# A change to a kernel

A Trainium2 kernel in Tile. Each change is traced through the code before it is run; then its result is given, and at the end why.

## The inputs

From the reference program:

~~~python
D_MODEL = 1024
BATCH = 1
SEQ = 128
DEPTH = 2
DEC_BATCH = 1
DEC_SEQ = 512
PAST_LEN = 256
GRID_W = 64
N_MIXERS = 2
N_NA_LAYERS = (DEPTH + 1) // 2
N_SSM_LAYERS = DEPTH // 2
NA_HEADS = 16
HEAD_DIM = D_MODEL // NA_HEADS
ATTN_SCALE = HEAD_DIM ** -0.5
WIN_R = 8
WIN_C = 16
Q_BLOCK_C = 16
KEY_BLOCK_C = 2 * WIN_C
ATTN_Q_BLOCK = 128
SSM_GROUP = 16
SSM_GROUPS = D_MODEL // SSM_GROUP
SSM_STATE = 64
N_DIR = 2
D_FF = -(-8 * D_MODEL // (3 * 256)) * 256
N_MOD = 6
EPS = 1e-6
kernel_name = "hybrid_natten_s5_diffusion_step"
~~~

The reference program's inputs, by name, type and shape:

~~~text
x_prompt: float32 [1, 128, 1024]
x_sample: float32 [1, 512, 1024]
cache_k: float32 [1, 1, 256, 16, 64]
cache_v: float32 [1, 1, 256, 16, 64]
state_ssm_re: float32 [1, 1, 2, 64, 64]
state_ssm_im: float32 [1, 1, 2, 64, 64]
c: float32 [1, 1024]
c_ctx: float32 [1024]
norm_mix: float32 [2, 1024]
norm_ffn: float32 [2, 1024]
ada_w: float32 [2, 1024, 6144]
ada_b: float32 [2, 6144]
na_w_qkv: float32 [1, 1024, 3072]
na_w_o: float32 [1, 1024, 1024]
na_q_gain: float32 [1, 64]
na_k_gain: float32 [1, 64]
na_rpb: float32 [1, 16, 15, 31]
ssm_lambda_re: float32 [1, 2, 64, 64]
ssm_lambda_im: float32 [1, 2, 64, 64]
ssm_log_step: float32 [1, 2, 64]
ssm_b_re: float32 [1, 2, 64, 64, 16]
ssm_b_im: float32 [1, 2, 64, 64, 16]
ssm_c_re: float32 [1, 2, 64, 16, 64]
ssm_c_im: float32 [1, 2, 64, 16, 64]
ssm_d: float32 [1, 1024]
ssm_w_glu: float32 [1, 1024, 2048]
ffn_w1: float32 [2, 1024, 2816]
ffn_w3: float32 [2, 1024, 2816]
ffn_w2: float32 [2, 2816, 1024]
~~~

## The kernel

This version passes the check below. Parts that the changes do not touch are left out, as marked.

~~~python
import itertools
import math
from contextlib import ExitStack
import numpy as np
import concourse.bass as bass
import concourse.tile as tile
from concourse import mybir
from concourse.masks import make_identity
F32 = mybir.dt.float32
F32R = mybir.dt.float32r
BF16 = mybir.dt.bfloat16
F16 = mybir.dt.float16
I32 = mybir.dt.int32
AF = mybir.ActivationFunctionType
ALU = mybir.AluOpType
AX = mybir.AxisListType
PSUM = bass.MemoryType.PSUM
DRAM = bass.MemoryType.DRAM
P = 128
D = 1024
KT = D // P
NTOK = 640
HALF = 320
NCTX = 128
HEADS = 16
HD = 64
NPAIR = HEADS // 2
PAST = 256
DFF = 2816
FT = DFF // P
EPS = 1e-6
NEG = -1.0e30
GROUPS = 64
GC = 16
TC = 8
GT = P // GC
NST = 64
NCOL = 81
WROW = 82
NPW = 9
LC = 16
LL = 64
MAGIC = 12582912.0
INV2PI = 1.0 / (2.0 * math.pi)
PI_A = 6.28125
PI_B = float(np.float32(np.uint32(int(np.float32(2 * math.pi - 6.28125).view(np.uint32)) & 0xFFFFF000).view(np.float32)))
PI_C = float(np.float32(2 * math.pi - PI_A - PI_B))
# ... lines 48 to 50 left out
FF_CHUNKS = (8, 8, 6)
BW = 2 * 648 + 16
NP = 96
SH, SC, GA = 0, 1, 2
KEY0 = (0, 64, 192, 256)
VT = {-1: (0,), 0: (1, 2), 1: (5, 6), 2: (6, 7), 3: (3, 4)}
BTYPE = (0, 1, 1, 2)
JOB = 40
def tail_order(n, tail=4):
    r = [(m, h) for m in range(n - tail) for h in range(2)]
    return r + [(m, h) for h in range(2) for m in range(n - tail, n)]
def head_order(n, head=2):
    return [(m, h) for h in range(2) for m in range(head)] + [(m, h) for m in range(head, n) for h in range(2)]
def psplit(ap):
    v = ap.rearrange("p (t j) -> p t j", j=LC + LL)
    return ((0, v[:, :, 0:LC]), (1, v[:, :, LC:]))
class Kernel:
    def __init__(self, tc, a, o, dbg=None, stop=None):
        self.tc, self.nc, self.a, self.o, self.dbg, self.stop = tc, tc.nc, a, o, dbg or {}, stop
    def load_w(self, src, nk):
        nc = self.nc
        raw = self.wraw.tile([P, KT, P], F32, tag="wraw", name="wraw")
        nc.sync.dma_start(raw[:, :nk, :], src)
        pool, tag = self.wsets[self.wi % len(self.wsets)]
        self.wi += 1
        wh = pool.tile([P, KT, P], F32R, tag="wh" + tag, name="wh")
        wl = pool.tile([P, KT, P], F32R, tag="wl" + tag, name="wl")
        nc.scalar.activation(wh[:, :nk, :], raw[:, :nk, :], AF.Copy)
        nc.vector.tensor_tensor(wl[:, :nk, :], raw[:, :nk, :], wh[:, :nk, :], op=ALU.subtract)
        return wh, wl
    def wpool(self, es, name, raw, sets):
        self.wraw = es.enter_context(self.tc.tile_pool(name=name + "r", bufs=raw, side="right", reuse_waits="tile"))
        p = es.enter_context(self.tc.tile_pool(name=name, bufs=1, side="right", reuse_waits="tile"))
        self.wsets = [(p, f"{name}{i}") for i in range(sets)]
        self.wi = 0
    def htiles(self, raw=False):
        tiles = [[self.hp.tile([P, 4 * 648], F32R, tag=tag, name=tag) for _ in range(2)] for tag in ("hh", "hl")]
        parts = [[t[k // 4][:, (k % 4) * 648 : (k % 4) * 648 + NTOK] for k in range(KT)] for t in tiles]
        return (parts, tiles) if raw else parts
    def btiles(self, n):
        parts = []
        for _ in range(2):
            t = [self.bp.tile([P, BW], F32R, tag="b", name="bt") for _ in range((n + 1) // 2)]
            parts.append([t[k // 2][:, (k % 2) * 648 : (k % 2) * 648 + NTOK] for k in range(n)])
        return parts
    def linear(self, ps, w, h, nk, c0, ks=None):
        for k in range(nk) if ks is None else ks:
            for i, (x, y) in enumerate(((0, 0), (0, 1), (1, 0))):
                self.nc.tensor.matmul(
                    ps, w[x][:, k, :], h[y][k][:, c0 : c0 + HALF],
                    start=(k == 0 and i == 0), stop=(k == nk - 1 and i == 2),
                )
    def bank(self, name):
        self.bi = (self.bi + 1) % len(self.banks)
        return self.banks[self.bi].tile([P, HALF], F32, tag="mm", name=name)
    def rstd(self, out, ms, dim):
        nc = self.nc
        t = self.npool.tile([P, HALF], F32, tag="rs", name="rs", bufs=1)
        nc.scalar.activation(out, ms, AF.Abs_reciprocal_sqrt, bias=self.eps, scale=1.0 / dim)
        nc.scalar.activation(t, out, AF.Square)
        nc.vector.scalar_tensor_tensor(t, ms, dim * EPS, t, op0=ALU.add, op1=ALU.mult)
        nc.vector.tensor_scalar(t, t, -0.5 / dim, 1.5, op0=ALU.mult, op1=ALU.add)
        nc.vector.tensor_tensor(out, t, out, op=ALU.mult)
    def later(self, which, ft, layer=1):
        with self.tc.issue_after(self.mark.ins):
            self.ada(layer, which, (ft,))
    def ada(self, layer, which, fts):
        nc = self.nc
        for ft in fts:
            raw = self.adap.tile([P, D], F32, tag="adaw", name="adaw")
            nc.sync.dma_start(raw, self.a["ada"][layer, which * KT + ft])
            for cond in range(2):
                junk = self.adap.tile([P, D], BF16, tag="adaj", name="adaj", bufs=1)
# ... lines 124 to 130 left out
            if which in (1, 4):
                gn = self.normg[:, layer, which // 3, ft : ft + 1]
                nc.vector.tensor_scalar(dst, src, b, 1.0, op0=ALU.add, op1=ALU.add)
                nc.vector.tensor_scalar(dst, dst, gn, None, op0=ALU.mult)
            else:
                nc.vector.tensor_scalar(dst, src, b, None, op0=ALU.add)
    def modcol(self, layer, which, ft, cond):
        return self.mod[:, layer, which, ft, cond : cond + 1]
    def sumsq_add(self, half, m):
        nc = self.nc
        x = self.x[:, m, half * HALF : (half + 1) * HALF]
        if m == 0:
            nc.scalar.activation(self.acc[half], x, AF.Square)
            return
        s = self.npool.tile([P, HALF], F32, tag="xr", name="sq", bufs=4)
        nc.scalar.activation(s, x, AF.Square)
        if m < KT - 1:
            nc.vector.tensor_tensor(self.acc[half], self.acc[half], s, op=ALU.add)
        else:
            ms = self.aux.tile([P, HALF], F32, tag="aux", name="ms")
# ... lines 151 to 154 left out
    def modulate(self, x, rs, layer, sub, k, segs):
        nc = self.nc
        t = self.npool.tile([P, HALF], F32, tag="xr", name="xr", bufs=4)
        nc.vector.tensor_tensor(t, x, rs, op=ALU.mult)
        for c, ti in segs(t):
            nc.vector.tensor_scalar(
                ti, ti, self.modcol(layer, 3 * sub + SC, k, c), self.modcol(layer, 3 * sub + SH, k, c),
                op0=ALU.mult, op1=ALU.add,
            )
        return t
    def split(self, hi, lo, x):
        self.nc.scalar.activation(hi, x, AF.Copy)
        self.mark = self.nc.vector.tensor_tensor(lo, x, hi, op=ALU.subtract)
    def residual(self, x, m, c0, ps, gate_which, layer):
        nc = self.nc
        xs = x[:, m, c0 : c0 + HALF]
        for (c, xi), (_, pi) in zip(psplit(xs), psplit(ps)):
            nc.vector.scalar_tensor_tensor(xi, pi, self.modcol(layer, gate_which, m, c), xi, op0=ALU.mult, op1=ALU.add)
    def move(self, dst, src):
        self.nc.sync.dma_start(dst.bitcast(F32), src.bitcast(F32))
    def dump(self, name, ap):
        if name in self.dbg:
            self.nc.sync.dma_start(self.dbg[name], ap)
    def run(self):
        tc, nc, a = self.tc, self.nc, self.a
        with ExitStack() as es:
            pool = lambda name, bufs=1, **kw: es.enter_context(tc.tile_pool(name=name, bufs=bufs, **kw))
            cp = pool("const")
            self.dp = pool("dp", space=DRAM)
            self.xp, self.hp = pool("xp"), pool("hp", 2)
            self.ident = cp.tile([P, P], F32, name="ident")
            make_identity(nc, self.ident)
            self.ones = cp.tile([P, P], F32, name="ones")
            nc.gpsimd.memset(self.ones, 1.0)
            self.eps = cp.tile([P, 1], F32, name="eps")
            nc.gpsimd.memset(self.eps, EPS)
            self.halfpi = cp.tile([P, 1], F32, name="halfpi")
            nc.gpsimd.memset(self.halfpi, math.pi / 2)
            x0 = self.xp.tile([P, KT, NTOK], F32, tag="x", name="x0")
            self.cs = cp.tile([P, 2, D], F32, name="cs")
            self.adab = cp.tile([P, 2, 6, KT], F32, name="adab")
            nc.sync.dma_start(self.adab, a["ada_b"])
            self.normg = cp.tile([P, 2, 2, KT], F32, name="normg")
            nc.sync.dma_start(self.normg, a["norms"])
            self.macc = cp.tile([P, 2, 6, KT, 2], F32, name="macc")
            self.mod = cp.tile([P, 2, 6, KT, 2], F32, name="mod")
            self.lt = cp.tile([P, 7, GROUPS], F32, name="lt")
            self.e16 = cp.tile([P, 2, GROUPS], F32, name="e16")
            self.bi, self.rs = 0, [None, None]
            with ExitStack() as l0:
                right = lambda name, bufs, l=l0: l.enter_context(tc.tile_pool(name=name, bufs=bufs, side="right", reuse_waits="tile"))
                psum = lambda name, bufs: l0.enter_context(tc.tile_pool(name=name, bufs=bufs, space=PSUM))
                self.wpool(l0, "w0", 2, 4)
                self.mm = psum("mm", 2)
                with ExitStack() as l1:
                    self.adap = right("adap", 2, l1)
                    self.attention_layer(x0)
                self.adap = right("adapf", 1)
                self.accp, self.bp = pool("accp", 2, reuse_waits="tile"), pool("bp", 8, reuse_waits="tile")
                self.npool = right("npool", 2)
                self.prep = ExitStack()
                self.sp = right("sp", 1, self.prep)
                self.banks = [psum("mmf", 4)] * 4 + [self.mm] * 2
                self.aux = psum("auxf", 2)
                self.attention_out()
                if self.stop == "attn":
                    return
                self.bg = self.ssm_prep()
                self.ffn(0)
            self.dump("x2", self.x)
            if self.stop == "ffn0":
                return
            with ExitStack() as l1:
                right = lambda name, bufs: l1.enter_context(tc.tile_pool(name=name, bufs=bufs, side="right", reuse_waits="tile"))
                self.wraw = right("w1r", 2)
                self.ssm_layer()
                self.adap, self.npool = right("adap1", 2), right("npool1", 2)
                p = right("w1", 1)
                self.wsets = [(p, f"w1{i}") for i in range(6)]
                self.wi = 0
                psum = lambda name, bufs: l1.enter_context(tc.tile_pool(name=name, bufs=bufs, space=PSUM))
                self.banks = [psum("mmg", 6)] * 6
                self.aux = psum("auxg", 2)
                self.glu()
                self.dump("x3", self.x)
                if self.stop == "ssm":
                    return
                self.bg = iter(())
                self.ffn(1)
    def attention_layer(self, x0):
        tc, nc, a = self.tc, self.nc, self.a
        with ExitStack() as es:
            pool = lambda name, bufs=1, **kw: es.enter_context(tc.tile_pool(name=name, bufs=bufs, **kw))
            self.psS = pool("psS", 3, space=PSUM)
            self.psT = pool("psT", 2, space=PSUM)
            self.aux = pool("aux", 1, space=PSUM)
            self.ap = pool("ap", 2)
            self.gain = self.ap.tile([P, P], F32, name="gain", bufs=1)
            self.gcol = self.ap.tile([P, 2], F32, name="gcol", bufs=1)
            self.mhalf = self.ap.tile([P, 8], F32, name="mhalf", bufs=1)
            nc.gpsimd.memset(self.mhalf, -0.5)
            self.h = self.htiles()
            jobs = [("qk", 0), ("v", 0), ("qk", 1)]
            for c in range(1, NPAIR // 2):
                jobs += [("qk", 2 * c), ("v", c), ("qk", 2 * c + 1)]
            self.jobs = iter(jobs)
            self.jw, self.jqk, self.jv = [], {}, {}
            self.start(x0)
            ot = self.xp.tile([P, NPAIR, NTOK], F32, tag="x", name="ot")
            fill = itertools.chain(self.projections(len(jobs) - 1), self.out_start(ot))
            ada = iter([(wh, ft) for ft in range(KT) for wh in (GA, 4, 3)])
            units = [(hp, b, j) for hp in range(NPAIR) for b in range(-1, 4) for j in range(2)]
            n = len(units)
            goal = [0]
            for i in range(n):
                goal.append(goal[-1] + ((5, 7)[i // 10 % 2] if i < n - 10 else 2))
            at, st = -JOB, {}
            self.turned = []
            with tc.manual_schedule(engines={nc.tensor.engine}):
                for i in range(-3, n + 1):
                    to = (-24, -12, 0)[i + 3] if i < 0 else goal[min(i + 1, len(goal) - 1)]
                    if i + 3 < n:
                        st[i + 3] = self.scores(*units[i + 3])
                    if i > 0 and units[i - 1][2]:
                        self.turn(st[i - 1], ot)
                        if i % 10 == 0:
                            self.turned.append(i // 10 - 1)
                    half = at + (to - at) // 2
                    while at < half:
                        next(fill, None)
                        at += 1
                    if 0 <= i + 1 < n:
                        self.weigh(st[i + 1])
                    while at < to:
                        next(fill, None)
                        at += 1
                    if 0 <= i < n:
                        self.values(st[i], st.get(i - 1))
                    if i >= 0 and i % 10 in (1, 4, 7):
                        w = next(ada, None)
                        if w:
                            self.later(*w, 0)
                    if i == 1:
                        with tc.high_priority(offset=-4000):
                            self.ssm_lambda(self.ap)
                for _ in fill:
                    pass
                self.out_split(ot)
            self.dump("ot", ot)
    def start(self, x0):
        nc, a = self.nc, self.a
        h = self.h
        ct = self.ap.tile([P, KT, 2], F32, name="condt", bufs=1)
        nc.sync.dma_start(ct, a["cond_t"])
        cr = self.ap.tile([1, 2 * D], F32, tag="vp", name="condr", bufs=3)
        nc.sync.dma_start(cr, a["cond"])
        for k in range(0, KT, 2):
            nc.sync.dma_start(x0[:, k : k + 2, :], a["x_old"][:, k : k + 2, :])
        nc.sync.dma_start(self.gain, a["kgain"].broadcast_to([P, P]))
        nc.sync.dma_start(self.gcol, a["qkgain"])
        nc.gpsimd.tensor_scalar(self.gcol[:, 0:1], self.gcol[:, 0:1], HD**-0.5, None, op0=ALU.mult)
        nc.scalar.activation(ct, ct, AF.Silu)
        for i in range(4):
            ps = self.psT.tile([P, 512], F32, tag="pt", name="csps")
            nc.tensor.matmul(ps, self.ones[0:1, :], cr[:, i * 512 : (i + 1) * 512], start=True, stop=True)
            nc.scalar.activation(self.cs.rearrange("p c d -> p (c d)")[:, i * 512 : (i + 1) * 512], ps, AF.Silu)
        ms = [self.psS.tile([P, 512], F32, tag="s", name="ms") for _ in range(2)]
        for k in range(KT):
            sq = self.ap.tile([P, 2, NTOK], F32, tag="qkl", name="sq0")[:, 0, :]
            nc.scalar.activation(sq, x0[:, k, :], AF.Square)
            for i in range(2):
                nc.tensor.matmul(ms[i][:, :HALF], self.ones, sq[:, i * HALF : (i + 1) * HALF], start=(k == 0), stop=(k == KT - 1))
        self.ada(0, SC, range(2))
        sh = [self.mm.tile([P, 512], F32, tag="mm", name="shps") for _ in range(2)]
        for k in range(KT):
            raw = self.ap.tile([P, D], F32, tag="vp", name="adas", bufs=3)
            nc.sync.dma_start(raw, a["ada_sh"][k])
            for i in range(2):
                nc.tensor.matmul(sh[i][:2, :], ct[:, k, :], raw[:, i * 512 : (i + 1) * 512], start=(k == 0), stop=(k == KT - 1))
        self.fetch()
        row = self.ap.tile([P, 2, 512], F32, tag="qkl", name="shrow")[:2]
        tp = self.psT.tile([P, 512], F32, tag="pt", name="shT")
# ... lines 337 to 344 left out
        rs = self.ap.tile([P, 2, NTOK], F32, tag="qkh", name="rs0")
# ... lines 346 to 356 left out
        self.jqk[0] = [self.ap.tile([P, 2, NTOK], F32R, tag=tag, name=tag) for tag in ("qkh", "qkl")]
        ps = [self.mm.tile([P, 512], F32, tag="mm", name="qkps") for _ in range(2)]
        ps += [self.psS.tile([P, 512], F32, tag="s", name="qkps") for _ in range(3)]
# ... lines 360 to 371 left out
        for t in range(5):
            self.qk_store(n.pop(0), t, 1, 0)
            if t < 3:
                n.append(self.qk_norm(ps[t + 2][:, :256], 1))
    def fetch(self):
        job = next(self.jobs, None)
        if job is None:
            return
        src = self.a["w_qk" if job[0] == "qk" else "w_v"][job[1]]
        w = [self.load_w(src[i], KT) for i in range(2)]
        v = lambda ap: ap.rearrange("p a b -> p (a b)").rearrange("p (k n) -> p k n", n=256)
        self.jw.append((job, [[v(w[i][part]) for i in range(2)] for part in range(2)]))
    def token_matmuls(self, ps, t, w, k):
        for i, (x, y) in enumerate(((0, 0), (0, 1), (1, 0))):
            self.nc.tensor.matmul(
                ps, self.h[x][k][:, t * P : (t + 1) * P], w[y][k // 4][:, k % 4, :],
                start=(k == 0 and i == 0), stop=(k == KT - 1 and i == 2),
            )
    def projections(self, n):
        late = []
        for _ in range(n):
            self.fetch()
            (kind, i), w = self.jw.pop(0)
            if kind == "qk":
                self.jqk[i] = [self.ap.tile([P, 2, NTOK], F32R, tag=tag, name=tag) for tag in ("qkh", "qkl")]
            else:
                for pr in range(2):
                    self.jv[2 * i + pr] = self.ap.tile([P, 3, 10, P], BF16, tag="vp", name="vp", bufs=3)
            for t0, n in ((0, 2), (2, 2), (4, 1)):
                ps = self.mm.tile([P, 512], F32, tag="mm", name="qkps")
                for t in range(t0, t0 + n):
                    for k in range(KT):
                        self.token_matmuls(ps[:, (t - t0) * 256 : (t - t0 + 1) * 256], t, w, k)
                        yield
                    if late:
                        self.qk_store(*late.pop())
                if kind == "qk":
                    late.append((self.qk_norm(ps[:, : n * 256], n), t0, n, i))
                else:
                    self.v_split(i, ps[:, : n * 256].rearrange("p (t h d) -> p t h d", h=2, d=P), t0, n)
            if kind == "v":
                for pr in range(2):
                    self.v_rest(2 * i + pr)
        for _ in range(8):
            yield
        self.qk_store(*late.pop())
    def qk_norm(self, ps, n):
        nc = self.nc
        v = lambda ap: ap.rearrange("p (t d) -> p t d", d=HD)
        g = 4 * n
        w = g * HD
        sq = self.ap.tile([P, 512], F32, tag="nn", name="sqn", bufs=2)[:, :w]
        nc.scalar.activation(sq, ps, AF.Square)
        ss = self.ap.tile([P, 8], F32, tag="ss", name="ss", bufs=4)[:, :g]
        nc.vector.tensor_reduce(ss, v(sq), axis=AX.X, op=ALU.add)
        nc.gpsimd.tensor_scalar(ss, ss, 1.0 / HD, EPS, op0=ALU.mult, op1=ALU.add)
        nc.gpsimd.tensor_tensor(ss, ss, self.mhalf[:, :g], op=ALU.pow)
        y = self.ap.tile([P, 512], F32, tag="yn", name="yn", bufs=2)[:, :w]
        nc.vector.tensor_tensor(v(y), v(ps), ss.unsqueeze(2).broadcast_to([P, g, HD]), op=ALU.mult)
        return y
    def qk_store(self, y, t0, n, hp):
        nc = self.nc
        if t0 == 0:
            kn = self.ap.tile([P, P], F32, tag="kn", name="kn", bufs=1)
            nc.gpsimd.tensor_tensor(kn, y[:, P : 2 * P], self.gain, op=ALU.mult)
            nc.sync.dma_start(self.o["new_k"][:, hp * P : (hp + 1) * P], kn)
        tq = self.psT.tile([P, 512], F32, tag="pt", name="tq")
        for i in range(2):
            for t in range(n):
                nc.tensor.transpose(tq[:, (i * n + t) * P : (i * n + t + 1) * P], y[:, (2 * t + i) * P : (2 * t + i + 1) * P], self.ident)
        for i in range(2):
            hi, lo = (d[:, i, t0 * P : (t0 + n) * P] for d in self.jqk[hp])
            src, g = tq[:, i * n * P : (i + 1) * n * P], self.gcol[:, i : i + 1]
            nc.scalar.activation(hi, src, AF.Copy, scale=g)
            nc.vector.scalar_tensor_tensor(lo, src, g, hi, op0=ALU.mult, op1=ALU.subtract)
    def v_parts(self, dst, src):
        nc = self.nc
        rr = self.ap.tile([P, 2, P], F32, tag="rr", name="rr")[:, : src.shape[1], :]
        nc.scalar.activation(dst(0), src, AF.Copy)
        nc.vector.tensor_tensor(rr, src, dst(0), op=ALU.subtract)
        nc.scalar.activation(dst(1), rr, AF.Copy)
        nc.vector.tensor_tensor(dst(2), rr, dst(1), op=ALU.subtract)
    def v_split(self, c, ps, t0, n):
        nc = self.nc
        if t0 == 0:
            y = self.ap.tile([P, 2 * P], F32, tag="rr", name="vnew")
            nc.scalar.activation(y, ps[:, 0].rearrange("p h d -> p (h d)"), AF.Copy)
            nc.sync.dma_start(self.o["new_v"][:, c * 2 * P : (c + 1) * 2 * P], y)
        for pr in range(2):
            vp = self.jv[2 * c + pr]
            self.v_parts(lambda i: vp[:, i, t0 : t0 + n, :], ps[:, :, pr, :])
    def v_rest(self, hp):
        nc, vp = self.nc, self.jv[hp]
        nc.vector.tensor_copy(vp[:HD, :, 5:8, :], vp[HD:, :, 1:4, :])
        nc.vector.tensor_copy(vp[HD:, :, 5:8, :], vp[:HD, :, 2:5, :])
        cv = self.ap.tile([P, 2, P], F32, tag="ck", name="cv", bufs=1)
        nc.sync.dma_start(cv, self.a["cache_v"][hp])
        self.v_parts(lambda i: vp[:, i, 8:10, :], cv)
    def scores(self, hp, b, j):
        nc, a = self.nc, self.a
        if b < 0 and j == 0:
            ck = self.ap.tile([P, PAST], F32, tag="ck", name="ck", bufs=1)
            nc.sync.dma_start(ck, a["cache_k"][hp])
            c = [self.ap.tile([P, PAST], F32R, tag=tag, name=tag) for tag in ("ch", "cl")]
            nc.scalar.activation(c[0], ck, AF.Copy, scale=-1.0)
            nc.vector.scalar_tensor_tensor(c[1], ck, -1.0, c[0], op0=ALU.mult, op1=ALU.subtract)
            bm = [self.ap.tile([P, 3, PAST], F32, tag="bm", name="bm") for _ in range(2)]
            for i in range(2):
                nc.sync.dma_start(bm[i], a["bias"][2 * hp + i])
            self.pair = c, bm
        c, bm = self.pair
        rows = slice(j * HD, (j + 1) * HD)
        qk, qc = self.jqk[hp], NCTX * (b + 1)
        s = self.psS.tile([P, 512], F32, tag="s", name="s")
        p = self.ap.tile([P, 512], F32, tag="p", name="p")
        sm = self.ap.tile([P, 8], F32, tag="sm", name="sm", bufs=4)
        three = ((0, 0), (0, 1), (1, 0))
        n, kc = (P, 0) if b < 0 else (PAST, NCTX + KEY0[b])
        if b >= 0:
            for i, (x, y) in enumerate(three):
                nc.tensor.matmul(s[:, PAST:], qk[x][rows, 0, qc : qc + P], c[y][rows, :], start=(i == 0), stop=(i == 2))
        for i, (x, y) in enumerate(three):
            nc.tensor.matmul(s[:, :n], qk[x][rows, 0, qc : qc + P], qk[y][rows, 1, kc : kc + n], start=(i == 0), stop=(i == 2))
        if b < 0:
            self.mark = nc.vector.tensor_reduce(sm[:, 0:1], s[:, :n], axis=AX.X, op=ALU.max, negate=True)
            nc.scalar.activation(p[:, :n], s[:, :n], AF.Exp, bias=sm[:, 0:1], accum_out=sm[:, 1:2])
        else:
            n = 2 * PAST
            self.mark = nc.vector.tensor_reduce(sm[:, 3:4], s[:, PAST:], axis=AX.X, op=ALU.min)
            nc.vector.tensor_tensor_reduce(
                s[:, :PAST], s[:, :PAST], bm[j][:, BTYPE[b], :], -1.0, sm[:, 3:4], op0=ALU.add, op1=ALU.min, accum_out=sm[:, 0:1]
            )
            nc.scalar.activation(p, s, AF.Exp, bias=sm[:, 0:1], scale=-1.0, accum_out=sm[:, 1:2])
        nc.vector.reciprocal(sm[:, 2:3], sm[:, 1:2])
        return {"hp": hp, "b": b, "j": j, "n": n, "p": p, "sm": sm}
    def weigh(self, u):
        nc, n, p = self.nc, u["n"], u["p"]
        pt = self.psT.tile([P, 512], F32, tag="pt", name="pt")
        for i in range(n // P):
            nc.tensor.transpose(pt[:, i * P : (i + 1) * P], p[:, i * P : (i + 1) * P], self.ident)
        u["w"] = ph, pl = [self.ap.tile([P, 512], F16, tag=tag, name=tag) for tag in ("ph", "pl")]
        nc.scalar.activation(ph[:, :n], pt[:, :n], AF.Copy)
        nc.vector.tensor_tensor(pl[:, :n], pt[:, :n], ph[:, :n], op=ALU.subtract)
    def values(self, u, before):
        nc, j, b, vp = self.nc, u["j"], u["b"], self.jv[u["hp"]]
        if j == 0:
            u["otok"] = self.ap.tile([P, P], F32, tag="otok", name="otok")
            u["po"] = self.aux.tile([P, 512], F32, tag="aux", name="po")
        else:
            u["otok"], u["po"] = before["otok"], before["po"]
        ph, pl = u["w"]
        vt = VT[b] + ((8, 9) if b >= 0 else ())
        o = u["po"][:, j * HD : (j + 1) * HD]
        i = 0
        for t, v in enumerate(vt):
            for x, part in ((ph, 0), (ph, 1), (ph, 2), (pl, 0), (pl, 1)):
                nc.tensor.matmul(
                    o, x[:, t * P : (t + 1) * P], vp[:, part, v, j * HD : (j + 1) * HD],
                    start=(i == 0), stop=(i == 5 * len(vt) - 1),
                )
                i += 1
        nc.scalar.activation(u["otok"][:, j * HD : (j + 1) * HD], o, AF.Copy, scale=u["sm"][:, 2:3])
    def turn(self, u, ot):
        nc, hp, b = self.nc, u["hp"], u["b"]
        pt = u["po"][:, 256 : 256 + P]
        nc.tensor.transpose(pt, u["otok"], self.ident)
        if b < 0:
            dst = ot[:, hp, :].rearrange("p (t j) -> p t j", t=TC)[:, :, 0:LC]
            src = pt.rearrange("p (j t) -> p t j", t=TC)
            nc.scalar.activation(dst, src, AF.Copy)
        else:
            for g in range(2):
                dst = ot[:, hp, :].rearrange("p (c j) -> p c j", c=TC)[:, :, LC:].rearrange("p c (r g) -> p c r g", g=8)[:, :, :, 2 * b + g]
                src = pt[:, g * 64 : (g + 1) * 64].rearrange("p (r c) -> p c r", c=8)
                nc.scalar.activation(dst, src, AF.Copy)
    def out_split(self, ot):
        while self.turned:
            k = self.turned.pop(0)
            self.split(self.out[0][k], self.out[1][k], ot[:, k, :])
    def out_start(self, ot):
        self.out = self.htiles()
        self.ow = {0: self.load_w(self.a["w_o"][0], KT)}
        while len(self.turned) < NPAIR - 1:
            yield
        self.out_split(ot)
        self.ops = {}
        for half in range(2):
            self.ops[half] = self.mm.tile([P, HALF], F32, tag="mm", name="mmps")
            for k in range(KT - 1):
                self.linear(self.ops[half], self.ow[0], self.out, KT, half * HALF, (k,))
                yield
    def attention_out(self):
        nc, a, o = self.nc, self.a, self.out
        x = self.xp.tile([P, KT, NTOK], F32, tag="x", name="x1")
        self.x = x
        for k in range(0, KT, 2):
            nc.sync.dma_start(x[:, k : k + 2, :], a["x_new"][:, k : k + 2, :])
        self.acc = [self.accp.tile([P, HALF], F32, tag="acc", name="acc") for _ in range(2)]
        self.fh = self.btiles(KT)
        w, norm = self.ow, self.ffn_norm(0)
        for m, half in tail_order(KT):
            c0 = half * HALF
            if m not in w:
                w[m] = self.load_w(a["w_o"][m], KT)
            if m == 0:
                ps = self.ops[half]
                self.linear(ps, w[m], o, KT, c0, (KT - 1,))
            else:
                ps = self.bank("mmps")
                self.linear(ps, w[m], o, KT, c0)
            self.residual(x, m, c0, ps, GA, 0)
            self.sumsq_add(half, m)
            self.tail(norm, m, half)
        for _ in norm:
            pass
        self.dump("x1", x)
    def tail(self, norm, m, half, n=4):
        if half and KT - n <= m < KT - 1:
            for _ in range(KT * (m + 1 - KT + n) // (n - 1) - KT * (m - KT + n) // (n - 1)):
                next(norm, None)
    def ffn_norm(self, layer):
        for half in range(2):
            c = slice(half * HALF, (half + 1) * HALF)
            for k in range(KT):
                h = self.modulate(self.x[:, k, c], self.rs[half], layer, 1, k, psplit)
                self.split(self.fh[0][k][:, c], self.fh[1][k][:, c], h)
                yield
    def ffn(self, layer):
        nc, a, x, h = self.nc, self.a, self.x, self.fh
        self.acc = [self.accp.tile([P, HALF], F32, tag="acc", name="acc") for _ in range(2 * (1 - layer))]
        todo = [(5, ft, layer) for ft in range(KT)]
        if layer == 0:
            todo += [(wh, ft, 1) for wh in (SC, SH, GA, 4) for ft in range(KT)]
        f0 = 0
        for ci, nf in enumerate(FF_CHUNKS):
            last = ci == len(FF_CHUNKS) - 1
            norm = self.ssm_input() if last and layer == 0 else iter(())
            g = self.htiles()
            w = {}
            for f, half in head_order(nf, 2 if ci == 0 else 0):
                if f not in w:
                    w[f] = [self.load_w(a[f"w{i}_{layer}"][f0 + f], KT) for i in (1, 3)]
                c0 = half * HALF
                p1 = self.bank("p1")
                p3 = self.bank("p3")
                self.linear(p1, w[f][0], h, KT, c0)
                self.linear(p3, w[f][1], h, KT, c0)
                s = self.npool.tile([P, HALF], F32, tag="xr", name="silu", bufs=4)
                self.turnstile = nc.scalar.activation(s, p1, AF.Silu)
                nc.vector.tensor_tensor(s, s, p3, op=ALU.mult)
                self.split(g[0][f][:, c0 : c0 + HALF], g[1][f][:, c0 : c0 + HALF], s)
                next(self.bg, None)
                if half and todo:
                    self.later(*todo.pop(0))
            w = {}
            for m, half in tail_order(KT, 4 if last else 0):
                if m not in w:
                    w[m] = self.load_w(a[f"w2_{layer}"][m, :, f0 : f0 + nf, :], nf)
                c0 = half * HALF
                ps = self.bank("p2")
                self.linear(ps, w[m], g, nf, c0)
                self.residual(x, m, c0, ps, 5, layer)
                if last:
                    if layer == 0:
                        self.sumsq_add(half, m)
                        self.tail(norm, m, half)
                    else:
                        nc.sync.dma_start(self.o["y"][:, m, c0 : c0 + HALF], x[:, m, c0 : c0 + HALF])
                if half:
                    next(self.bg, None)
                    if todo:
                        self.later(*todo.pop(0))
            f0 += nf
            if ci == 1 and layer == 0:
                for _ in self.bg:
                    pass
                self.prep.close()
                self.ssm = ExitStack()
                self.tables = self.ssm.enter_context(self.tc.tile_pool(name="tables", bufs=2, reuse_waits="tile"))
                self.tab = {0: self.ssm_tables(0)}
        for _ in norm:
            pass
    def cmul(self, e, outr, outi, ar, ai, br, bi, tmp, neg=False):
        e.tensor_tensor(outr, ar, br, op=ALU.mult)
        e.tensor_tensor(tmp, ai, bi, op=ALU.mult)
        e.tensor_tensor(outr, outr, tmp, op=ALU.subtract)
        e.tensor_tensor(outi, ar, bi, op=ALU.mult)
        e.tensor_tensor(tmp, ai, br, op=ALU.mult)
        e.tensor_tensor(outi, outi, tmp, op=ALU.add)
    def trig_arg(self, out, th, t):
        e = self.nc.vector
        e.tensor_scalar(t, th, INV2PI, MAGIC, op0=ALU.mult, op1=ALU.add)
        e.tensor_scalar(t, t, -MAGIC, None, op0=ALU.add)
        for i, c in enumerate((PI_A, PI_B, PI_C)):
            e.scalar_tensor_tensor(out, t, -c, out if i else th, op0=ALU.mult, op1=ALU.add)
        e.tensor_scalar(out, out, PI32, -PI32, op0=ALU.min, op1=ALU.max)
    def exp(self, out, x, t, r, i):
        e = self.nc.vector
        e.tensor_scalar(x, x, 88.0, -87.0, op0=ALU.min, op1=ALU.max)
        e.tensor_scalar(t, x, 1.0 / math.log(2.0), MAGIC, op0=ALU.mult, op1=ALU.add)
        e.tensor_scalar(t, t, -MAGIC, None, op0=ALU.add)
        for n, c in enumerate((LN2_A, LN2_B)):
            e.scalar_tensor_tensor(r, t, -c, r if n else x, op0=ALU.mult, op1=ALU.add)
        e.tensor_scalar(t, t, 127.0, float(1 << 23), op0=ALU.add, op1=ALU.mult)
        e.tensor_copy(i, t)
# ... lines 677 to 680 left out
    def ssm_lambda(self, pool):
        nc, e = self.nc, self.nc.vector
        lam = pool.tile([P, 12, GROUPS], F32, name="lam", bufs=1)
# ... lines 684 to 718 left out
    def ssm_prep(self):
        nc, a = self.nc, self.a
        sp, e = self.sp, nc.vector
        G, L = GROUPS, 2 * NST
        are, aim, fre, fim, _, c8, s8 = (self.lt[:, i] for i in range(7))
        qd = self.dp.tile([2 * KT, TC, 2, 4, L], F32, name="qd")
        ch = sp.tile([P, 5, G], F32, tag="tmp", name="chain")
        t = ch[:, 4]
        v, n = (fre, fim), (ch[:, 0], ch[:, 1])
        for k in range(TC):
            ps = self.aux.tile([P, 512], F32, tag="aux", name="zT")
            for i in range(2):
                nc.tensor.transpose(ps[:G, i * L : (i + 1) * L], v[i], self.ident)
            z = sp.tile([G, 2, L], F32, tag="qb", name="zk")
# ... lines 733 to 736 left out
            if k < TC - 1:
                self.cmul(e, n[0], n[1], v[0], v[1], are, aim, t)
                v, n = n, ((ch[:, 2], ch[:, 3]) if k == 0 else v)
            if k % 2:
                yield
        pt = sp.tile([P, 2, NPW, G], F32, name="ptab")
        ch = sp.tile([P, 5, G], F32, tag="tmp", name="chain")
# ... lines 744 to 757 left out
        self.bbp = sp.tile([P, 2, GT // 2, 3, GC], F32, name="bbp")
        nc.gpsimd.memset(self.bbp.rearrange("p i g k c -> p (i g k c)"), 0.0)
        dcol = sp.tile([48, G], F32, name="dcol")
        nc.sync.dma_start(dcol[32:48], a["ssm_d"])
        yield
        self.bd = self.dp.tile([KT, P, 2, GT, L], F32, name="bd")
        self.cd = self.dp.tile([KT, 2, P, 2, GT // 2, P], F32, name="cd")
        self.md = self.dp.tile([KT, 2, P, GT // 2, P], F32, name="md")
        self.ed = self.dp.tile([KT, P, 2, GT, NCOL], F32, name="ed")
# ... lines 767 to 781 left out
    def rotations(self, g0, c8, s8):
        nc, sp = self.nc, self.sp
        et = sp.tile([P, 2, GT, LL + 1 + NCOL], F32, tag="A", name="etab")
# ... lines 785 to 791 left out
        while n < LL:
            tmp = sp.tile([P, GT, 32], F32, tag="etmp", name="etmp")[:, :, :n]
# ... lines 794 to 796 left out
            n *= 2
        return et
    def store_rotations(self, ct, et):
        nc = self.nc
        g0 = ct * GT
        en, ex = et[:, :, :, : LL + 1], et[:, :, :, LL + 1 :]
        e = nc.gpsimd
        for i in range(2):
            e.tensor_copy(ex[:NST, i, :, 0 : LC + 1], en[:NST, i, :, 1 : LC + 2])
            e.tensor_copy(ex[:NST, i, :, LC + 1 :], en[:NST, i, :, 1:])
            e.tensor_copy(ex[NST:, i, :, 0 : LC + 1], en[NST:, i, :, LC::-1])
            e.tensor_copy(ex[NST:, i, :, LC + 1 :], en[NST:, i, :, LL:0:-1])
            e.tensor_copy(self.e16[:, i, g0 : g0 + GT], en[:, i, :, LC])
        e.dma_start(self.ed[ct].rearrange("p i g c -> p (i g) c"), ex.rearrange("p i g c -> p (i g) c"))
    def input_matrices(self, ct, h, qd):
        nc, a, sp = self.nc, self.a, self.sp
        n = 8 * NST
        qb = sp.tile([P, 2, 2, n], F32, tag="qb", name="qb")
        nc.sync.dma_start(qb[:, 0].rearrange("p i x -> p (i x)"), qd[2 * ct + h].rearrange("t i g l -> t (i g l)").unsqueeze(1).broadcast_to([TC, GC, 2 * n]))
        nc.sync.dma_start(qb[:, 1].rearrange("p i x -> p (i x)"), a["ssm_bc"][2 * ct + h].unsqueeze(0).broadcast_to([TC, GC, 2 * n]))
        o = sp.tile([P, 2, n], F32, tag="o", name="bout")
        tmp = sp.tile([P, n], F32, tag="tmp", name="btmp")
        self.cmul(nc.vector, o[:, 0, :], o[:, 1, :], qb[:, 0, 0, :], qb[:, 0, 1, :], qb[:, 1, 0, :], qb[:, 1, 1, :], tmp)
        nc.sync.dma_start(self.bd[ct, :, :, 4 * h : 4 * h + 4, :].rearrange("p i g l -> p i (g l)"), o)
    def chunk_outputs(self, ct, h, pt, fe):
# ... lines 822 to 824 left out
        cb = sp.tile([P, 2, 2, n, GC], F32, tag="cb", name="cb")
        nc.sync.dma_start(cb.rearrange("p a i g c -> p (a i g c)"), a["ssm_cb"][2 * ct + h])
        co = sp.tile([P, 2, n, NPW, GC], F32, tag="co", name="co")
        tmp = sp.tile([P, n, NPW, GC], F32, tag="tmp", name="ctmp")
# ... lines 829 to 838 left out
        tmp = sp.tile([P, n, GC], F32, tag="tmp", name="bbt")
        self.cmul(e, bb[:, 0, :, 2, :], bb[:, 1, :, 2, :], cb[:, 1, 0], cb[:, 1, 1], fr, fi, tmp)
        e.tensor_scalar(bb[:, 1, :, 2, :], bb[:, 1, :, 2, :], -1.0, None, op0=ALU.mult)
        for i in range(2):
            e.tensor_copy(bb[:NST, i, :, 0, :], bb[:NST, i, :, 2, :])
            e.tensor_copy(bb[NST:, i, :, 1, :], bb[NST:, i, :, 2, :])
        return co, bb
    def chunk_response(self, ct, h, c, dcol):
        nc, sp, e = self.nc, self.sp, self.nc.vector
# ... lines 848 to 850 left out
        dm = sp.tile([48, n, GC], F32, tag="dm", name="dm")
# ... lines 852 to 855 left out
        td = self.dp.tile([GC, n, (2 * TC - 1) * GC], F32, tag="td", name="td", bufs=2)
        kk = sp.tile([48, n, NPW * GC], F32, tag="o", name="kk")
        for j in range(0, n, 2):
            ps = self.aux.tile([P, 512], F32, tag="aux", name="kkps")
# ... lines 860 to 874 left out
    def ssm_input(self):
        nc, x = self.nc, self.x
        self.ut = [[self.bp.tile([P, BW], F32, tag="b", name=name) for _ in range(KT // 2)] for name in ("u", "uu")]
# ... lines 878 to 881 left out
        for half in range(2):
            for k in range(KT):
                t = self.npool.tile([P, HALF], F32, tag="xr", name="xr", bufs=4)
                nc.vector.tensor_tensor(t, x[:, k, half * HALF : (half + 1) * HALF], self.rs[half], op=ALU.mult)
                dst = u[k // 2][:, 4 * half : 4 * half + 4, k % 2, :]
                for (c, ti), di in zip(psplit(t), (dst[:, :, :LC], dst[:, :, LC + 1 :])):
                    scale, shift = self.modcol(1, SC, k, c), self.modcol(1, SH, k, c)
                    if k % 2:
                        nc.scalar.activation(di, ti, AF.Identity, bias=shift, scale=scale)
                    else:
                        nc.vector.tensor_scalar(di, ti, scale, shift, op0=ALU.mult, op1=ALU.add)
                if k % 2:
                    for t in range(4 * half, 4 * half + 4):
                        dst = self.ut[1][k // 2][t * GC : (t + 1) * GC, : 2 * 648].rearrange("p (g n) -> p g n", g=GT)
                        e = nc.gpsimd if half and t % 2 else nc.sync
                        e.dma_start(dst, u[k // 2][:, t].rearrange("p k j -> p (k j)"))
                yield
    def ssm_tables(self, ct):
        nc = self.nc
        bt = self.tables.tile([P, 2, GT, 2 * NST], F32, tag="bt", name="bt")
        nc.sync.dma_start(bt, self.bd[ct])
        et = self.tables.tile([P, 2, GT * NCOL], F32, tag="et", name="et")
        nc.sync.dma_start(et, self.ed[ct].rearrange("p i g c -> p i (g c)"))
        cm = [self.tables.tile([P, 2, GT // 2, P], F32, tag="cm", name="cm") for _ in range(2)]
        for h in range(2):
            nc.sync.dma_start(cm[h], self.cd[ct, h])
        return bt, et, cm
    def ssm_layer(self):
        tc, nc, a = self.tc, self.nc, self.a
        NW = GT * WROW
        NX = GT * NCOL
        uu = lambda g, ct: self.ut[1][ct // 2][:, (g * 2 + ct % 2) * NCOL : (g * 2 + ct % 2) * NCOL + NP]
        u = self.u
        with self.ssm as es:
            pool = lambda name, bufs=1, **kw: es.enter_context(tc.tile_pool(name=name, bufs=bufs, **kw))
# ... lines 917 to 921 left out
            s0 = rp.tile([P, 2, GROUPS], F32, name="s0")
            nc.sync.dma_start(s0, a["ssm_s0"])
            fin = self.lt[:, 0:2]
            dmask = rp.tile([P, WROW], F32, name="dmask")
# ... lines 926 to 928 left out
            w = [rp.tile([P, NW + 1], F32, name=f"w{i}") for i in range(2)]
            xb = rp.tile([P, 8 * NX + 16], F32, name="xb")
            nc.gpsimd.memset(xb, 0.0)
            xts = [[[(h * 4 + i * 2 + j) * NX for j in range(2)] for i in range(2)] for h in range(2)]
            dc = rp.tile([P, NW + 1], F32, name="dec")
# ... lines 934 to 937 left out
            def states(ct):
                tab = self.tab.pop(ct) if ct in self.tab else self.ssm_tables(ct)
                mt = [mp.tile([P, GT // 2, P], F32, tag="mt", name="mt", bufs=2) for _ in range(2)]
                for h in range(2):
                    self.loaded = nc.sync.dma_start(mt[h], self.md[ct, h])
                ps = []
                for i in range(2):
                    s = psa.tile([P, 2, 512], F32, tag=f"s{i}", name="sps")
                    for g in range(GT):
                        nc.tensor.matmul(s[:, g // 4, (g % 4) * NP : (g % 4 + 1) * NP], tab[0][:, i, g], uu(g, ct), start=True, stop=True)
                    ps.append(s[:, :, : 4 * NP].rearrange("p b (g c) -> p b g c", c=NP)[:, :, :, :NCOL])
                return ps, *tab[1:], mt
            ahead = states(0)
            for ct in range(KT):
# ... lines 952 to 960 left out
                for i in range(2):
                    t1 = mp.tile([P, NX], F32, tag="t1", name="t1")
                    t2 = mp.tile([P, NX], F32, tag="t2", name="t2")
                    nc.vector.tensor_tensor(v4(t1), ps[i], v4(cs), op=ALU.mult)
                    nc.vector.tensor_tensor(v4(t2), ps[1 - i], v4(sn), op=ALU.mult)
                    nc.vector.tensor_tensor(w3[i], g3(t1), g3(t2), op=(ALU.subtract if i else ALU.add))
                if ct < KT - 1:
                    ahead = states(ct + 1)
                vs = []
                for i in range(2):
                    nc.scalar.activation(w[i][:NST, LC + 1 : NW : WROW], s0[:NST, i, g0 : g0 + GT], AF.Copy)
                    nc.scalar.activation(w[i][NST:, WROW : NW + 1 : WROW], s0[NST:, i, g0 : g0 + GT], AF.Copy)
                    v = mp.tile([P, NW + 1], F32, tag=f"v{i}", name="v")
# ... lines 974 to 976 left out
                    nc.scalar.activation(fin[NST:, i, g0 : g0 + GT], v[NST:, 0:NW:WROW], AF.Copy)
                    vs.append(g3(v[:, :NW])[:, :, 1:])
                for i in range(2):
                    for j, e in enumerate((cs, sn)):
                        nc.vector.scalar_tensor_tensor(
                            g3(xb[:, xt[i][j] : xt[i][j] + NX]), vs[i ^ j], -1.0 if i or j else 1.0, g3(e), op0=ALU.mult, op1=ALU.mult
                        )
                y = psa.tile([P, 2, 512], F32, tag="y", name="y")
# ... lines 985 to 991 left out
                if ct % 2 == 0:
                    zg = mp.tile([P, GT, 2, LC + LL], F32, tag="zg", name="zg")
# ... lines 994 to 1007 left out
            fo = mp.tile([P, 2, GROUPS], F32, tag="t1", name="fo")
            ft = mp.tile([P, GROUPS], F32, tag="t2", name="ft")
# ... lines 1010 to 1014 left out
    def load_b(self, src):
        nc = self.nc
        raw = self.wraw.tile([P, KT, P], F32, tag="wraw", name="wraw")
        nc.sync.dma_start(raw, src)
        w = [self.bp.tile([P, BW], F32R, tag="b", name="bw")[:, : KT * P].rearrange("p (k n) -> p k n", n=P) for _ in range(2)]
        self.split(w[0], w[1], raw)
        return w
    def glu(self):
        nc, a, x, z, w = self.nc, self.a, self.x, self.z, self.gw
        self.acc = [self.accp.tile([P, HALF], F32, tag="acc", name="acc") for _ in range(2)]
# ... lines 1025 to 1029 left out
        for m, half in tail_order(KT, 3):
            if m not in w:
                w[m] = [self.load_w(a["w_glu"][i * KT + m], KT) for i in range(2)]
            c0 = half * HALF
            pg, pv = early[half] if m == 0 else [self.bank(n) for n in ("pg", "pv")]
            ks = range(KT - 2, KT) if m == 0 else None
            self.linear(pg, w[m][1], z, KT, c0, ks)
            self.linear(pv, w[m][0], z, KT, c0, ks)
            s = self.npool.tile([P, HALF], F32, tag="xr", name="sig", bufs=4)
# ... lines 1039 to 1049 left out
def perm_features():
    p = np.arange(D).reshape(KT, GT, GC)
    return np.ascontiguousarray(p.transpose(0, 2, 1)).reshape(-1)
def perm_layer0():
    s = np.arange(512).reshape(8, 8, 8).transpose(1, 0, 2).reshape(-1)
    return np.concatenate([np.arange(128), 128 + s])
def perm_layer1():
    p = np.arange(128).reshape(LC, TC)
    s = 128 + np.arange(512).reshape(LL, TC)
    return np.concatenate([p, s], 0).T.reshape(-1)
def bias_index():
    idx = np.full((3, 2, 8, 8, 4, 8, 8), 15 * 31, np.int64)
    for kind, blk in enumerate((0, 1, 3)):
        col0 = min(max(blk * 16 - 8, 0), 32)
        g2, r, c, kg, kr, kc = np.meshgrid(*[np.arange(n) for n in (2, 8, 8, 4, 8, 8)], indexing="ij")
        qcol = blk * 16 + g2 * 8 + c
        kcol = col0 + kg * 8 + kc
        rel = kcol - np.clip(qcol - 8, 0, 48)
        ok = (rel >= 0) & (rel < 16)
        dc = np.clip(kcol - qcol, -15, 15)
        idx[kind] = np.where(ok, (kr - r + 7) * 31 + dc + 15, 15 * 31)
    return idx.reshape(3, 128, 256).transpose(1, 0, 2)
def wtiles(w, n_in, n_out):
    return np.ascontiguousarray(w.reshape(n_in, P, n_out, P).transpose(2, 1, 0, 3))
def layout(i):
    fp, p0, p1 = perm_features(), perm_layer0(), perm_layer1()
# ... lines 1076 to 1087 left out
    r["qkgain"] = np.stack([np.tile(i["na_q_gain"][0], 2), np.tile(i["na_k_gain"][0], 2)], 1)
    r["kgain"] = np.tile(i["na_k_gain"][0], 2)[None]
# ... lines 1090 to 1114 left out
    r["ssm_s0"] = s0.transpose(1, 3, 0, 2).reshape(2 * NST, 2, GROUPS)
    return {k: np.ascontiguousarray(v) for k, v in r.items()}
OUTS = {
    "new_k": (NCTX, D),
# ... lines 1119 to 1123 left out
def kernel(**inputs):
# ... lines 1125 to 1128 left out
    for name, v in layout({k: np.asarray(v) for k, v in inputs.items()}).items():
        arrays[f"in_{name}"] = v
        ins[name] = nc.dram_tensor(f"in_{name}", v.shape, mybir.dt.from_np(v.dtype), kind="ExternalInput").ap()
    for name, shape in OUTS.items():
        outs[name] = nc.dram_tensor(f"out_{name}", shape, F32, kind="ExternalOutput").ap()
# ... lines 1134 to 1139 left out
    state = lambda v: np.ascontiguousarray(v.reshape(2, NST, GROUPS).transpose(0, 2, 1))[None, None]
    return (
        np.ascontiguousarray(y[:NCTX])[None], np.ascontiguousarray(y[NCTX:])[None],
        heads(got["out_new_k"]), heads(got["out_new_v"]), state(got["out_st_re"]), state(got["out_st_im"]),
    )
~~~

## The check

Each version is built for the chip and then run in the instruction-level simulator with its race detector on. The run must end, and the outputs must be finite and agree with the reference within bounds. A version can fail by a data race, a semaphore race, a deadlock, NaN or inf, wrong values, a read of memory that it has not written, or a refusal by the build. The simulator fills memory that was never written with NaN and refuses most reads of bytes that still belong to an earlier tile. Tile gives a tile its slot at its first write; tiles of one tag take their slots in the order in which the code first writes them, while other ready work may be reordered; a deadlock over slots is found when the kernel is built. The race detector takes semaphore waits and drains, with what follows from them, as order. Queue order serves between TensorE's matmuls and transposes, except in the row-tile case below; on another engine it does not order a compute instruction's write after an earlier compute instruction's read, whatever the distance. It also counts as data races, when nothing orders them, two engines on one PSUM bank and 32-partition quadrant, reads included; two matmuls from different row tiles of one tiling mode into one bank and quadrant; and two Pool instructions in which different Q7 cores both read or both write the same 16 partitions, the cores being counted from each operand's start partition. A wait on an engine's compute instruction covers its earlier compute instructions. Most reads of SBUF or PSUM bytes last written under another tensor's name are refused, padding included.

## Change 1, to the kernel above

~~~diff
--- before.py
+++ after.py
@@ -218,12 +218,12 @@
                 self.aux = psum("auxf", 2)
                 self.attention_out()
                 if self.stop == "attn":
-                    return
+                    return self.prep.close()
                 self.bg = self.ssm_prep()
                 self.ffn(0)
             self.dump("x2", self.x)
             if self.stop == "ffn0":
-                return
+                return self.ssm.close()
             with ExitStack() as l1:
                 right = lambda name, bufs: l1.enter_context(tc.tile_pool(name=name, bufs=bufs, side="right", reuse_waits="tile"))
                 self.wraw = right("w1r", 2)
@@ -271,10 +271,10 @@
             at, st = -JOB, {}
             self.turned = []
             with tc.manual_schedule(engines={nc.tensor.engine}):
-                for i in range(-3, n + 1):
-                    to = (-24, -12, 0)[i + 3] if i < 0 else goal[min(i + 1, len(goal) - 1)]
-                    if i + 3 < n:
-                        st[i + 3] = self.scores(*units[i + 3])
+                for i in range(-4, n + 1):
+                    to = (-30, -20, -10, 0)[i + 4] if i < 0 else goal[min(i + 1, len(goal) - 1)]
+                    if i + 4 < n:
+                        st[i + 4] = self.scores(*units[i + 4])
                     if i > 0 and units[i - 1][2]:
                         self.turn(st[i - 1], ot)
                         if i % 10 == 0:
@@ -283,8 +283,8 @@
                     while at < half:
                         next(fill, None)
                         at += 1
-                    if 0 <= i + 1 < n:
-                        self.weigh(st[i + 1])
+                    if 0 <= i + 2 < n:
+                        self.weigh(st[i + 2])
                     while at < to:
                         next(fill, None)
                         at += 1
@@ -420,7 +420,7 @@
         v = lambda ap: ap.rearrange("p (t d) -> p t d", d=HD)
         g = 4 * n
         w = g * HD
-        sq = self.ap.tile([P, 512], F32, tag="nn", name="sqn", bufs=2)[:, :w]
+        sq = self.ap.tile([P, 512], F32, tag="nn", name="sqn", bufs=1)[:, :w]
         nc.scalar.activation(sq, ps, AF.Square)
         ss = self.ap.tile([P, 8], F32, tag="ss", name="ss", bufs=4)[:, :g]
         nc.vector.tensor_reduce(ss, v(sq), axis=AX.X, op=ALU.add)
@@ -509,7 +509,7 @@
         pt = self.psT.tile([P, 512], F32, tag="pt", name="pt")
         for i in range(n // P):
             nc.tensor.transpose(pt[:, i * P : (i + 1) * P], p[:, i * P : (i + 1) * P], self.ident)
-        u["w"] = ph, pl = [self.ap.tile([P, 512], F16, tag=tag, name=tag) for tag in ("ph", "pl")]
+        u["w"] = ph, pl = [self.ap.tile([P, 512], F16, tag=tag, name=tag, bufs=3) for tag in ("ph", "pl")]
         nc.scalar.activation(ph[:, :n], pt[:, :n], AF.Copy)
         nc.vector.tensor_tensor(pl[:, :n], pt[:, :n], ph[:, :n], op=ALU.subtract)
     def values(self, u, before):
~~~

### Trace

1. The diff, in order.
 - `return self.prep.close()` and `return self.ssm.close()`: the two `stop` exits.
 - The loop starts at -4, the warm-up targets become `(-30, -20, -10, 0)`, and `scores` runs for unit i+4 (tags s, p, sm, ch, cl, ck, bm; reads `jqk`).
 - `weigh` runs for unit i+2 (tags pt, ph, pl; reads p).
 - `sqn`, tag nn, goes from 2 buffers to 1.
 - ph and pl go from 2 buffers to 3.

2. The stop exits. With `stop=None`, neither branch runs. Both lines are inert for the checked run.

3. Space. The nn tag loses 512 x 4 = 2048 bytes per partition. ph and pl gain 512 x 2 = 1024 bytes each, 2048 together. The sum is zero. PSUM pools are untouched.

4. nn with one slot. `nc.scalar.activation(sq, ps, AF.Square)` writes it, and `nc.vector.tensor_reduce(ss, v(sq), ...)` is its only reader. The next Square waits for that reduce through the slot release. The reduce needs only an ss slot (4), released after the `y` multiply of an earlier call. No cycle arises.

5. Does sm, still 4 slots, deadlock with five units live? At iteration 0, unit 4's first sm write (`tensor_reduce`) needs unit 0's slot, whose last reader is `scale=u["sm"][:, 2:3]` in `values(0)`, later in the same iteration.
 - TensorE order in iteration 0 is scores(4), fill, weigh(2), fill, values(0). The scores(4) matmuls write only s, not sm.
 - s has 3 slots. s(4) takes the slot of s(1), released by exp(1), whose sm(1) is among the first four.
 - weigh(2) needs p(2), written by exp(2) with sm(2), also among the first four. p(2) takes the slot of p(0), freed by weigh(0) at iteration -2.
 - So reduce(4) waits on values(0), and values(0) does not need reduce(4). Other Vector work may be scheduled ahead of it. The wait costs time and closes without a cycle.
 - A middle trip, i=40: reduce(44) waits on values(40). scores(44) needs exp(41), whose sm slot was freed by values(37). The same reasoning holds.

6. ph and pl. weigh(i+2) takes the slot of unit i-1, read last by values(i-1) in the previous iteration. With 3 slots, units i, i+1 and i+2 fit. pt is released by the two copies into ph and pl, which can therefore proceed.

7. `jv` against `values`. Units 0 and 1 need `v_rest(0)`. Job v0 covers next() calls 1 to 40, and call 41 runs `v_rest`. values(0) follows `to = goal[1] = 5`, that is 45 calls. That order is kept.

8. `jqk` against the earlier scores. Does every pair's query and key tile get written, in program order, before scores reads it? The call count equals `at + 40`, because `at` starts at `-JOB`. The lines left out of `start` prepare pair 0, and `projections(len(jobs) - 1)` covers the remaining eleven jobs: v0, qk1, qk2, v1, qk3, and so on, 40 yields each (5 token tiles x 8 k).
 Job qk1 is calls 41 to 80:
 - tiles t=0,1 yield at 41 to 56; call 57 runs `qk_norm` for them;
 - t=2 yields at 57 to 64; call 65 runs `if late: self.qk_store(...)` for tiles 0,1;
 - t=3 yields at 65 to 72; call 73 runs `qk_norm` for tiles 2,3;
 - t=4 yields at 73 to 80; call 81 runs `qk_store` for tiles 2,3;
 - tile 4 is stored at call 89, after the first 8 yields of the next job.

9. When scores(u) runs. Under the new loop it is at iteration u-4, before that iteration's fill, so `at = goal[u-4]`. For the first ten units goal rises by 5, so goal[6]=30 and goal[8]=40.
 - Unit 10 (pair 1, b=-1): at 30, 70 calls. It reads tile 0 only (`kc = 0`, n=128). Stored at call 65, so it is covered.
 - Unit 11: 75 calls, same tile, covered.
 - Unit 12 (pair 1, b=0, j=0): `KEY0[0]` is 0, so `kc = 128`, n=256. Keys are columns 128:384, tiles 1 and 2. It runs at iteration 8 with at=40, that is 80 calls. Tile 2 is stored by call 81.
 So the matmul reading `qk[y][rows, 1, kc : kc + n]` is emitted one call ahead of the `qk_store` that writes columns 256:384 of `jqk[1]`.

10. Does the count agree with the passing version? There scores(12) ran at iteration 9 with goal[9]=45, that is 85 calls, at least 81. The passing constants clear the store by four calls; the new lead takes five away. The count is consistent.

11. Can Tile's dependencies repair the order? Dependencies follow accesses in the order traced. At scores(12) no write of columns 256:384 has been traced for this tile, so there is nothing to wait on; the later `qk_store` becomes a write after that read. `manual_schedule` on TensorE also fixes the matmul's place before those transposes. What lies in those bytes: in the printed lines, tag qkh is first `rs0`, then `jqk[0]`, then `jqk[1]`, in two slots, so `jqk[1]` takes the slot of `rs0`; qkl was likewise used by `sq0` and `shrow` before. The bytes either belong to an earlier tile or were never written. Either way the read is refused.

12. Other places. Unit 32 (pair 3): qk3 is calls 161 to 200, its tiles 2,3 are stored at call 201, and goal[28]=160 gives 200 calls. Unit 52: the store is at 321, goal[48]=280 gives 320. The same one-call shortfall recurs. Pair 2, from the job at calls 81 to 120, is early enough. `turn` and the single po slot keep their order; bm and ch/cl reuse follows earlier reads.

13. Weighing. The slot counts for sm, s, p, ph and pl close without a cycle, and space is level. The read of `jqk[1]` columns 256:384 before any write in program order is certain on every schedule and first met at unit 12. The forecast is a refused read of bytes not written under that tile.

Verdict before the run: it reads memory that it has not written, or goes out of bounds (chance of passing: 4 in 100).

### Result

The version read memory that it had not written, or went out of bounds.

~~~text
RuntimeError: Attempt to read data for sbuf tensor qkh_850 (id: 144) accessed memory that's potentially conflicting with
  - rs0_252 (line 345, 
~~~

## Trying a fix

Steps 8 to 11 found it: `qkh_850` is likely the high part of `jqk[1]`, in the slot that held `rs0_252` (line 345; the message is cut there). Step 12's shortfall recurs at unit 72 too: 440 calls against the store at 441. The fill needs an earlier start.

~~~diff
--- before.py
+++ after.py
@@ -269,5 +269,5 @@
             for i in range(n):
                 goal.append(goal[-1] + ((5, 7)[i // 10 % 2] if i < n - 10 else 2))
-            at, st = -JOB, {}
+            at, st = -JOB - 5, {}
             self.turned = []
             with tc.manual_schedule(engines={nc.tensor.engine}):
~~~

Every fill call moves five places earlier: unit 12 has 85 calls against 81, units 32, 52 and 72 have 205, 325 and 445 against 201, 321 and 441. Slot reuse stays behind its readers: `jqk[2]` is first stored at call 105, after unit 9's scores at 70, and `jv[3]` at 137, after values(9) at 95. No space changes. The risk left is a fault later in the run that the refused read hid. Chance of passing: 87 in 100.

The patched version passed the check.

The run confirms that the patched version keeps every stored tile ahead of its reader; it was not run on a chip. The patch cures the fault by moving producers, and adds no wait. It keeps all of change 1 and gives up only five fill calls that lay between later units, now made before the first `values`. Unit 72 needed no edit of its own, since one offset serves all pairs.

## Why change 1 failed

The rule is the stated check: most reads of bytes that still belong to an earlier tile are refused, and this matmul's read is one of them. Tile's dependencies follow accesses in the order traced, so a store traced later cannot order an earlier read. Before the change, the margin of four calls at unit 12 protected these lines.

A chip would be harmed too (not run): by the code, the matmul takes stale bytes as keys, giving wrong scores.

The trace in hindsight. The forecast was right, by the real cause. Step 9 decided it, with the call map of step 8, and step 10 rightly recovers the old margin. Step 7 is false where it says that units 0 and 1 need `v_rest(0)`. They have b=-1, so `VT[-1] = (0,)` without `(8, 9)` makes them read only tile 0 of `vp`, which `v_split` writes in call 17; tiles 5 to 9, which `v_rest` writes, are first read from unit 2 on. The slip is harmless, since `values(0)` comes after 45 calls either way. The message settles step 11's open alternative: the bytes belonged to an earlier tile, rather than being never written. That the simulator ran also settles the slot-cycle doubts of steps 4 to 6, since a deadlock over slots would have stopped the build. Step 12's shortfalls at units 32 and 52 recount correctly, but its list leaves out unit 72; the patched version has none of them. Step 2 assumes `stop=None`, and step 8 leaves pair 0 to left-out lines of `start`; neither affects the finding.

To carry over. When a software pipeline's lead grows while its producer is a generator driven by a call budget, count the calls made before each consumer and compare them with the call that emits the last store it reads, at every change of pair.
